# A change to a kernel

A Trainium2 kernel in raw Bass. Each change is traced through the code before it is run; then its result is given, and at the end why.

## The inputs

From the reference program:

~~~python
D_MODEL = 1024
BATCH = 1
SEQ = 512
DEPTH = 1
CHUNK = 64
GMLP_BLOCK = 128
GMLP_GROUPS = 8
GMLP_WIDTH = D_MODEL
GMLP_GROUP_WIDTH = GMLP_WIDTH // GMLP_GROUPS
HEAD_DIM = 64
N_HEADS = D_MODEL // HEAD_DIM
N_KV_HEADS = 4
WINDOW = 128
WINDOW_CHUNKS = WINDOW // CHUNK
ATTN_WIDTH = N_HEADS * HEAD_DIM
KV_WIDTH = N_KV_HEADS * HEAD_DIM
IN_SPLITS = (GMLP_WIDTH, GMLP_WIDTH, ATTN_WIDTH, KV_WIDTH, KV_WIDTH, D_MODEL, D_MODEL)
IN_WIDTH = sum(IN_SPLITS)
N_GROUPS = 4
EXPERTS_PER_GROUP = 8
N_EXPERTS = N_GROUPS * EXPERTS_PER_GROUP
TOP_K = 2
D_EXPERT = D_MODEL // 2
EPS = 1e-6
NEG_INF = -1e30
kernel_name = "hybrid_gmlp_swa_hmoe_block"
_drawn_inputs = setup_inputs
def setup_inputs(seed: int = 0) -> dict:
    key = jax.random.key(seed)
    ks = jax.random.split(key, 24)
    f32 = jnp.float32
    L = DEPTH
    def nrm(k, shape, scale):
        return jax.random.normal(k, shape, f32) * scale
    return {
        "x": nrm(ks[0], (BATCH, SEQ, D_MODEL), 1.0),
        "norm_mix_g": 1.0 + nrm(ks[1], (L, D_MODEL), 0.02),
        "w_in": nrm(ks[2], (L, D_MODEL, IN_WIDTH), D_MODEL ** -0.5),
        "gate_bias": nrm(ks[3], (L, 2 * D_MODEL), 0.1),
        "gmlp_ln_g": 1.0 + nrm(ks[4], (L, GMLP_WIDTH), 0.02),
        "gmlp_ln_b": nrm(ks[5], (L, GMLP_WIDTH), 0.02),
        "gmlp_w_s": nrm(ks[6], (L, GMLP_GROUPS, GMLP_BLOCK, GMLP_BLOCK), 0.5 * GMLP_BLOCK ** -0.5),
        "gmlp_b_s": 1.0 + nrm(ks[7], (L, GMLP_GROUPS, GMLP_BLOCK), 0.1),
        "attn_sinks": nrm(ks[8], (L, N_HEADS), 0.5),
        "w_branch_a": nrm(ks[9], (L, GMLP_WIDTH, D_MODEL), GMLP_WIDTH ** -0.5),
        "w_branch_b": nrm(ks[10], (L, ATTN_WIDTH, D_MODEL), ATTN_WIDTH ** -0.5),
        "w_out": nrm(ks[11], (L, D_MODEL, D_MODEL), D_MODEL ** -0.5),
        "norm_ffn_g": 1.0 + nrm(ks[12], (L, D_MODEL), 0.02),
        "w_router_group": nrm(ks[13], (L, D_MODEL, N_GROUPS), D_MODEL ** -0.5),
        "b_router_group": nrm(ks[14], (L, N_GROUPS), 0.01),
        "w_router_expert": nrm(ks[15], (L, D_MODEL, N_EXPERTS), D_MODEL ** -0.5),
        "b_router_expert": nrm(ks[16], (L, N_EXPERTS), 0.01),
        "w_gate": nrm(ks[17], (L, N_EXPERTS, D_MODEL, D_EXPERT), D_MODEL ** -0.5),
        "w_up": nrm(ks[18], (L, N_EXPERTS, D_MODEL, D_EXPERT), D_MODEL ** -0.5),
        "w_down": nrm(ks[19], (L, N_EXPERTS, D_EXPERT, D_MODEL), D_EXPERT ** -0.5),
        "norm_final_g": 1.0 + nrm(ks[20], (D_MODEL,), 0.02),
    }
def setup_inputs(seed=0):
    import zlib
    import numpy as np
    out = dict(_drawn_inputs(seed))
    spreads = {}
    factors = {'gmlp_ln_g': 3.913,
     'gmlp_ln_b': 4.912,
     'attn_sinks': 3.509,
     'b_router_group': 4.166,
     'b_router_expert': 3.314,
     'norm_final_g': 2.95}
    for name, (base, spread) in spreads.items():
        noise = np.random.default_rng([zlib.crc32(name.encode()), seed]).standard_normal(out[name].shape)
        drawn = base * np.exp(spread * noise) if base else spread * noise
        out[name] = __import__('jax').numpy.asarray(drawn.astype(out[name].dtype))
    for name, factor in factors.items():
        out[name] = (out[name] * factor).astype(out[name].dtype)
    return out
~~~

## The kernel

This version passes the check below. Parts that the changes do not touch are left out, as marked.

~~~python
from collections import namedtuple
from contextlib import ExitStack
import numpy as np
import concourse.bass as bass
from concourse import mybir
F32 = mybir.dt.float32
F32R = mybir.dt.float32r
BF16 = mybir.dt.bfloat16
I32 = mybir.dt.int32
ALU = mybir.AluOpType
ACT = mybir.ActivationFunctionType
AX = mybir.AxisListType
P = 128
# ... lines 14 to 17 left out
def build_block(nc, x, norm_mix_g, w_in, gate_bias, gmlp_ln_g, gmlp_ln_b, gmlp_w_s, gmlp_b_s,
# ... lines 19 to 21 left out
    _, SEQ, D = x.shape
# ... lines 23 to 29 left out
    REP = H // KVH
# ... lines 31 to 34 left out
    DE = w_gate.shape[3]
    FT = DE // P
# ... lines 37 to 51 left out
    ITERS = FIXED // 2 + HEAVY // 2 + RUNS
    LAST = ITERS - 1
# ... lines 54 to 60 left out
    assert HEAVY % (RUNS - 1) == HEAVY_RUN % 2 == OV_PAIRS % 4 == 0 and QUAD_ROUNDS[-1] == LAST
    assert GROUPS == KT == 8 and TT == 4 and KVH == 4 and REP == 4 and HD == ROWS == 64 and FT == 4
# ... lines 63 to 101 left out
    R = [at(f"R{u}", [P, 8 * DE], F32, kb) for u, kb in enumerate((0, 32, 48, 64, 16, 80, 144, 160))]
    first_gate = at("first_gate", [P, 8 * DE], F32, 8)
    gate_rest = at("gate_rest", [P, 2 * DE], F32, 200)
    first_down = [at(f"first_down{half}", [P, 4 * DE], F32, kb) for half, kb in enumerate((24, 136))]
# ... lines 106 to 110 left out
    y_hi = at("y_hi", [P, D], F32R, 136)
# ... lines 112 to 119 left out
    onehotT = [at(f"onehotT{b}", [P, SEQ], F32R, kb) for b, kb in enumerate((196, 206))]
    silu_g = at("silu_g", [P, DE], F32, 200)
    actT = at("actT", [P, FT, P], F32, 200)
    act_rows = at("act_rows", [P, FT, P], F32, 202)
# ... lines 124 to 129 left out
    result = at("result", [P, TT, D], F32, 32)
# ... lines 131 to 137 left out
    mean_sq, rstd, root_work = col(TT), col(TT), col(TT)
# ... lines 139 to 143 left out
    row_weight = [col(1) for _ in range(2)]
# ... lines 145 to 162 left out
    earlier = at("earlier", [P, P], BF16, 199)
# ... lines 164 to 173 left out
    with ctx:
        bank = [ctx.enter_context(nc.psum_tensor(f"bank{i}", [P, 512], F32)) for i in range(8)]
        def sem(name):
            return ctx.enter_context(nc.semaphore(name))
        WIDE, TALL = 4, 8
# ... lines 179 to 198 left out
        def tall(w, c0):
            add_unit(TALL, [(whole, w[:, c0:c0 + 256].rearrange("(k p) n -> p k n", p=P))])
# ... lines 201 to 225 left out
        x_loaded, x_reloaded = [sem(f"x_loaded{t}") for t in range(TT)], sem("x_reloaded")
        vecs_loaded = sem("vecs_loaded")
        consts_loaded, late_loaded = sem("consts_loaded"), sem("late_loaded")
        unit_loaded = [sem("unit_loaded0"), sem("unit_loaded1")]
        hi_split, lo_split = sem("hi_split"), sem("lo_split")
        half_used = sem("half_used")
        ident_made, iota_made, route_iotas_made = sem("ident_made"), sem("iota_made"), sem("route_iotas_made")
        vecs_psum = sem("vecs_psum")
        square_summed, vecs_ready = sem("square_summed"), sem("vecs_ready")
        eps_made, x_root_ready, x_normed, first_lo = (sem(n) for n in ("eps_made", "x_root_ready", "x_normed", "first_lo"))
        xnT_psum, xhi_ready, xnT_ready = (sem(n) for n in ("xnT_psum", "xhi_ready", "xnT_ready"))
        act_tile_done, act_tile_read = sem("act_tile_done"), sem("act_tile_read")
        dve_tile_done, gate_used = sem("dve_tile_done"), sem("gate_used")
        wsT_psum, wsT_ready, ln_ready = sem("wsT_psum"), sem("wsT_ready"), sem("ln_ready")
        va_psum, va_ready, kT_cleared = sem("va_psum"), sem("va_ready"), sem("kT_cleared")
        sv_done, sp_ready = sem("sv_done"), sem("sp_ready")
        alibi_ready, scores_done, scores_read, negmax_ready = (
            sem(n) for n in ("alibi_ready", "scores_done", "scores_read", "negmax_ready"))
        exp_done, probs_ready, turned, probsT_ready = (
            sem(n) for n in ("exp_done", "probs_ready", "turned", "probsT_ready"))
        pv_done, att_ready, merged_ready, h_ready = (
            sem(n) for n in ("pv_done", "att_ready", "merged_ready", "h_ready"))
        dve_step = sem("dve_step")
        hsq_summed, hg_ready, hgT_psum, hgT_a, hgT_b, rstd_ready = (
            sem(n) for n in ("hsq_summed", "hg_ready", "hgT_psum", "hgT_a", "hgT_b", "rstd_ready"))
        hn_hi_ready, hn_lo_ready = sem("hn_hi_ready"), sem("hn_lo_ready")
        router_scaled, logits_done, hgT_c = sem("router_scaled"), sem("logits_done"), sem("hgT_c")
        logits_ready = sem("logits_ready")
        route_sub, route_exp, picked_ready, choices_spread, ranks_done, routed = (
            sem(n) for n in ("route_sub", "route_exp", "picked_ready", "choices_spread", "ranks_done", "routed"))
        slot_loaded = [sem(f"slot_loaded{s}") for s in range(4)]
        over_slot_loaded = [sem(f"over_slot_loaded{s}") for s in range(4)]
        over_pair_free = sem("over_pair_free")
        Line = namedtuple("Line", "row_step onehot_ready pack_done pack_a pack_b gate_done up_done silu_ready rows_ready "
                          "rows_turned actT_ready y_left down_done y_hi_ready y_lo_ready weights_turned "
                          "row_weight_ready onehotT_ready spread_done h_added")
        main = Line(*(sem(name) for name in Line._fields))
        over = Line(*(sem("over_" + name) for name in Line._fields))
        ysq_summed, y_gained, out_stored = sem("ysq_summed"), sem("y_gained"), sem("out_stored")
        final_g_psum, final_g_ready = sem("final_g_psum"), sem("final_g_ready")
        y_mean_ready, y_root_ready = sem("y_mean_ready"), sem("y_root_ready")
        y_rstd_ready, last_spread = sem("y_rstd_ready"), sem("last_spread")
        result_low, result_high = sem("result_low"), sem("result_high")
# ... lines 269 to 275 stand in the diff
                    eng.wait_ge(half_used, c // 2 + 1)
                else:
                    eng.wait_ge(act_tile_done, 4 * (c // 2 + 1))
            elif c < GA:
                eng.wait_ge(act_tile_done, 8 + 2 * (c - Q + 1))
            elif c < WO:
                if (c - GA) % 2 == 0:
                    eng.wait_ge(act_tile_done, 28 + (c - GA) + 2)
                else:
                    eng.wait_ge(dve_tile_done, (c - GA) + 1)
            elif c % 2 == 0:
                eng.wait_ge(half_used, 3 + (c - WO) // 2)
            else:
# ... lines 289 to 302 stand in the diff
            ks = [step_at[i, m, a] for a in range(experts_of(i) // 2)]
            return [(k % 4, sum(PARTED.get(q, 32) for q in range(k % 4, k + 1, 4))) for k in ks]
        def over_slot(j, q, m):
            return [((3 * q + m) % 4, 32 * (3 * j + (3 * q + m) // 4 + 1))]
        STEPS = 2 * CHUNKS
        def step_of(n):
            return n // CHUNKS, n % CHUNKS
        block = ctx.enter_context(nc.Block())
        @block.sync
        def _(sp):
            def load_unit(c):
                if c >= 2:
# ... lines 315 to 320 left out
            def load_half(k, s, w, e, half):
                part = slice(half * 4 * DE, (half + 1) * 4 * DE)
                sp.dma_start(R[2 * (k % 4) + s][:, part].rearrange("p (a n) -> p a n", a=1),
                             w[0, bass.ds(e, 1), :, :].rearrange("a (p c) n -> p a (c n)", p=P)[:, :, part]
                             ).then_inc(slot_loaded[k % 4], 16)
            def load_step(slot, w, e0, e1, loaded=slot_loaded):
                for s, e in enumerate((e0, e1)):
# ... lines 328 to 372 left out
            def load_overflow():
                sp.wait_ge(routed, 1)
                n_over = sp.value_load(ov_count[0:1, 0:1], min_val=0, max_val=OV_TILES)
                with sp.If(n_over > 0):
                    with sp.Fori(0, OV_PAIRS // 4) as j:
                        for q in range(4):
# ... lines 379 to 382 left out
                            for m, w in enumerate((w_gate, w_up, w_down)):
                                load_step((3 * q + m) % 4, w, e0, e1, over_slot_loaded)
                    sp.wait_ge(over_pair_free, OV_PAIRS + 1)
            DONE = (main.gate_done, main.up_done, main.down_done)
            HALF_DONE = gate_half_done, up_half_done, down_half_done
            for i in range(1, ITERS):
# ... lines 389 to 397 left out
                for m, w in enumerate((w_gate, w_up, w_down)):
                    if i == 1 and m == 0:
                        continue
                    for a in range(n_e // 2):
# ... lines 402 to 415 left out
                            load_half(k, 1, w, e[1], 0)
                            sp.wait_ge(DONE[m4], i4 + 1)
                            if k in (5, 7, 10):
                                load_half(k, 0, w, e[0], 1)
                            if k == 4:
                                sp.dma_start(R[1][:, 4 * DE:6 * DE], flat(w, e[1])[:, 4 * DE:6 * DE]).then_inc(slot_loaded[0], 16)
                            else:
                                load_half(k, 1, w, e[1], 1)
                            continue
                        sp.wait_ge(DONE[m4], i4 + 1)
                        if k < LAST_STEPS[0]:
                            load_step(k % 4, w, chosen[2 * a], chosen[2 * a + 1])
# ... lines 428 to 444 stand in the diff
        def _(pool):
            pool.memset(ident[:, :], 0.0).then_inc(ident_made, 1)
            pool.wait_ge(ident_made, 1)
            pool.affine_select(out=ident[:, :], in_=ident[:, :], compare_op=ALU.not_equal, fill=1.0, base=0,
                               pattern=[[-1, P]], channel_multiplier=1).then_inc(ident_made, 1)
            pool.iota(dist_i[:, :], pattern=[[-1, P]], base=HD, channel_multiplier=1).then_inc(iota_made, 1)
            pool.wait_ge(att_ready, STEPS)
            pool.iota(row_iota[:, :], pattern=[[1, 2 * P]], base=0, channel_multiplier=0,
                      allow_small_or_imprecise_dtypes=True).then_inc(route_iotas_made, 1)
            pool.iota(expert_iota[:, :], pattern=[[1, NE]], base=0, channel_multiplier=0,
                      allow_small_or_imprecise_dtypes=True).then_inc(route_iotas_made, 1)
            pool.iota(first_row[:, :], pattern=[[ROWS, NE]], base=0, channel_multiplier=0,
# ... lines 457 to 473 left out
        def _(pe):
# ... lines 475 to 487 left out
            def wide_unit(c, kh, xT_hi, xT_lo, done, before_last=None):
# ... lines 489 to 491 left out
                for t in range(TT):
# ... lines 493 to 498 left out
                    for k in range(WIDE):
# ... lines 500 to 508 left out
                        first, last = (kh == 0 and k == 0), (kh == 1 and k == WIDE - 1)
                        pe.matmul(dst, xT_hi[:, kk, ts], w_h[:, k, :], start=first, stop=False)
                        pe.matmul(dst, xT_hi[:, kk, ts], w_l[:, k, :], start=False, stop=False)
                        mm = pe.matmul(dst, xT_lo[:, kk, ts], w_h[:, k, :], start=False, stop=last)
                    if kh == 1:
                        mm.then_inc(done, 1)
# ... lines 515 to 537 left out
            def tall_tile(c, m, dst, xT_hi, xT_lo, done):
# ... lines 539 to 546 left out
                mm.then_inc(done, 1)
# ... lines 548 to 550 left out
            def attention_slot(s):
                if s < STEPS:
                    pair, n = step_of(s)
# ... lines 554 to 560 left out
                    for r in range(REP):
                        for side in range(2):
                            mm = pe.matmul(bank[3 + s % 2][side * HD:(side + 1) * HD, r * P + lo:(r + 1) * P],
                                           qT[:, pair * REP + r, n * HD:(n + 1) * HD],
                                           kT[side][:, pair, (n - 1) * HD + lo:(n + 1) * HD], start=True, stop=True)
                    mm.then_inc(scores_done, 1)
                if 3 <= s < STEPS + 3:
                    pair, n = step_of(s - 3)
# ... lines 569 to 572 left out
                    for side in range(2):
                        kv = 2 * pair + side
# ... lines 575 to 693 left out
            def gather_first():
                def add_part(part, t, c):
                    last = part is hn_lo and t == TT - 1
                    mm = pe.matmul(bank[PACK_BANKS[c // 2]][:, (c % 2) * 2 * P:(c % 2 + 1) * 2 * P],
                                   part[:, t, c, :], onehot[:, t, :], start=(part is hn_hi and t == 0 and c % 2 == 0),
                                   stop=last, skip_group_check=True)
                    if last and c % 2 == 1:
# ... lines 701 to 719 left out
            def gather_rows(line, g):
                pe.wait_ge(line.onehot_ready, g)
                for c in range(KT):
                    for t in range(TT):
                        for part in (hn_hi, hn_lo):
                            mm = pe.matmul(bank[PACK_BANKS[c // 2]][:, (c % 2) * 2 * P:(c % 2 + 1) * 2 * P],
                                           part[:, t, c, :], onehot[:, t, :],
                                           start=(t == 0 and part is hn_hi), stop=(t == TT - 1 and part is hn_lo))
                    if c % 2 == 1:
                        mm.then_inc(line.pack_done, 1)
            def project(line, slots, odd, dst, done, packed=None, half_done=None, part_of=None):
# ... lines 731 to 743 left out
                mm.then_inc(done, 1)
# ... lines 745 to 752 left out
            def turn_rows(line, i):
                pe.wait_ge(line.rows_ready, i + 1)
                for c in range(FT):
                    mm = pe.transpose(bank[4][:, c * P:(c + 1) * P], act_rows[:, c, :], ident[:, :])
                mm.then_inc(line.rows_turned, 1)
            def project_down(line, slots, i, added, half_done=None):
# ... lines 759 to 763 left out
                dones = line.y_left, line.down_done
                if half_done is not None:
                    pe.wait_ge(spare_loaded, 48)
                    for c in range(FT):
                        for n in range(2):
                            for s in range(n_e):
                                w_s = R[5][:, c * D:(c + 1) * D] if s else first_down[c // 2][:, c % 2 * D:(c % 2 + 1) * D]
                                mm = pe.matmul(bank[5 + n][s * w:(s + 1) * w, :], actT[:, c, s * w:(s + 1) * w],
                                               w_s[:, n * 512:(n + 1) * 512],
                                               start=(c == 0), stop=(c == FT - 1))
                            if c == FT - 1:
                                mm.then_inc(dones[n], 1)
                        if c == FT // 2 - 1:
                            mm.then_inc(half_done, 1)
                    return
                for n, done in enumerate(dones):
                    if added is not None:
                        pe.wait_ge(line.h_added, added + n)
                    for c in range(FT):
                        for s in range(n_e):
                            mm = pe.matmul(bank[5 + n][s * w:(s + 1) * w, :], actT[:, c, s * w:(s + 1) * w],
                                           R[2 * slots[s // 2][0] + s % 2][:, c * D + n * 512:c * D + (n + 1) * 512],
                                           start=(c == 0), stop=(c == FT - 1))
                    mm.then_inc(done, 1)
# ... lines 788 to 795 stand in the diff
                                           start=(c == 0), stop=(c == FT - 1))
                        if c == FT - 1:
                            mm.then_inc(done, 1)
            def spread(line, i, n, odd):
                if n == 0:
                    pe.wait_ge(line.onehotT_ready, i + 1)
                    pe.wait_ge(line.y_lo_ready, 2 * i + 2)
                for t in range(TT):
                    if n == 1 and t == TT - 1:
                        pe.wait_ge(line.h_added, 8 * i + 1)
                    dst = bank[SPREAD_BANKS[n][t]][:, :]
                    pe.matmul(dst, onehotT[odd][:, t * P:(t + 1) * P], y_hi[:, n * 512:(n + 1) * 512], start=True, stop=False)
                    pe.matmul(dst, onehotT[odd][:, t * P:(t + 1) * P], y_lo[:, n * 512:(n + 1) * 512],
                              start=False, stop=True).then_inc(line.spread_done, 1)
            def start_final(j):
                n, t, b = FINAL[j]
                pe.matmul(bank[b][:, :], ident[:, :], h_tok[:, t, n * 512:(n + 1) * 512], start=True, stop=False)
            def high_final(j):
                n, t, b = FINAL[j]
                pe.matmul(bank[b][:, :], onehotT[LAST % 2][:, t * P:(t + 1) * P], y_hi[:, n * 512:(n + 1) * 512], start=False, stop=False)
            def low_final(j):
                n, t, b = FINAL[j]
                pe.matmul(bank[b][:, :], onehotT[LAST % 2][:, t * P:(t + 1) * P], y_lo[:, n * 512:(n + 1) * 512],
                          start=False, stop=True).then_inc(last_spread, 1)
# ... lines 820 to 823 left out
            for i in range(LAST):
# ... lines 825 to 849 left out
                project(main, slots_of(i, 0), odd, bank[0], main.gate_done, packed=None if odd else i + 1,
# ... lines 851 to 854 left out
                project(main, slots_of(i, 1), odd, bank[1], main.up_done, half_done=None if i else up_half_done)
# ... lines 856 to 867 left out
                project_down(main, slots_of(i, 2), i, 8 * (i - 1) + 3 if i else None, None if i else down_half_done)
                if odd:
                    pe.wait_ge(main.h_added, 8 * i)
                    gather_rows(main, i // 2 + 1)
            last, odd = LAST, LAST % 2
            pe.wait_ge(main.h_added, 8 * (last - 1))
            project(main, slots_of(last, 0), odd, bank[0], main.gate_done, packed=None if odd else last + 1)
            turn_weights(main, odd)
            for k in range(KT):
                mm = pe.matmul(bank[1 if k < 4 else 4][:, (k % 4) * P:(k % 4 + 1) * P],
                               final_gT[:, k:k + 1].to_broadcast([P, P]), ident[:, :], start=True, stop=True)
            mm.then_inc(final_g_psum, 1)
            spread(main, last - 1, 0, 1 - odd)
            pe.wait_ge(final_g_ready, 2)
            pe.wait_ge(main.silu_ready, last + 1)
# ... lines 883 to 917 stand in the diff
                      (vec_rows[KT:3 * KT, :], gate_bias[0].rearrange("(k p) -> k p", p=P)),
                      (vec_rows[3 * KT:4 * KT, :], norm_ffn_g[0].rearrange("(k p) -> k p", p=P)),
                      (vec_rows[4 * KT:5 * KT, :], norm_final_g.rearrange("(k p) -> k p", p=P))]
            for dst, src in consts:
                act.dma_start(dst, src).then_inc(vecs_loaded, 16)
            def split_hi(c):
                act.wait_ge(unit_loaded[c % 2], landed[c])
                if c >= 2:
                    wait_unit_used(act, c - 2)
                act.activation(whi[c % 2][:, :], raw[c % 2][:, :], ACT.Copy).then_inc(hi_split, 1)
            def start_unit(c):
                if c + 1 < UNITS:
# ... lines 930 to 935 left out
            def attention_slot(s):
                if 2 <= s < STEPS + 2:
# ... lines 938 to 942 left out
                    act.activation(probsT[s % 2][keys, :, :], bank[5 + s % 2][keys, :].rearrange("k (r q) -> k r q", r=REP),
                                   ACT.Copy).then_inc(probsT_ready, 1)
# ... lines 945 to 954 left out
            for t in range(TT):
                act.wait_ge(x_loaded[t], 16)
                act.activation(xn_tok[:, t, :], x_tok[:, t, :], ACT.Square, scale=float(D) ** -0.5,
# ... lines 958 to 964 left out
            for k in range(KT):
                act.wait_ge(xnT_psum, k + 1)
                act.activation(xnT_hi[:, k, :], bank[4 + k % 4][:, :], ACT.Copy, scale=mix_g[:, k:k + 1]).then_inc(xhi_ready, 1)
# ... lines 968 to 977 left out
            for c in range(Q, ZU):
                start_unit(c)
                for m in range(2):
# ... lines 981 to 984 left out
                    if 8 <= j < 10:
                        act.activation(kT[0][0:HD, j - 8, :], bank[j % 2][0:HD, :], ACT.Copy)
                        act.activation(kT[1][HD:P, j - 8, :], bank[j % 2][HD:P, :], ACT.Copy).then_inc(act_tile_read, 1)
                    else:
                        dst = qT[:, j, :] if j < 8 else vaT[:, j - 10, :]
                        act.activation(dst, bank[j % 2][:, :], ACT.Copy).then_inc(act_tile_read, 1)
# ... lines 991 to 997 left out
            for u in range(4):
                start_unit(GA + 2 * u)
                for m in range(2):
                    j = 2 * u + m
                    gate_tile(28 + j, ACT.Tanh, bias=gate_b[:, j:j + 1], scale=0.5)
# ... lines 1003 to 1006 left out
            for u in range(4):
                start_unit(GB + 2 * u)
                for m in range(2):
                    j = 2 * u + m
                    gate_tile(36 + j, ACT.Tanh, bias=gate_b[:, KT + j:KT + j + 1], scale=0.5)
# ... lines 1012 to 1014 left out
            def square_h(n, t):
# ... lines 1016 to 1018 left out
                act.activation(squares[:, :], h_tok[:, t, n * 512:(n + 1) * 512], ACT.Square, scale=float(D) ** -0.5,
                               accum_out=half_sq[:, TT * n + t:TT * n + t + 1]).then_inc(hsq_summed, 1)
            def copy_hgT(t, half):
                act.wait_ge(hgT_psum, t + 1)
                act.activation(hgT[t // 2][:, 4 * half:4 * half + 4, (t % 2) * P:(t % 2 + 1) * P],
                               bank[4 + 2 * (t % 2) + half][:, :].rearrange("p (c q) -> p c q", c=4),
                               ACT.Copy).then_inc(hgT_c if half else hgT_a, 1)
# ... lines 1026 to 1029 left out
            def scale_h(t):
                act.wait_ge(rstd_ready, t // 2 + 1)
                act.wait_ge(hg_ready, TT + t + 1)
                act.activation(hn_hi[:, t, :, :], hg[:, t, :, :], ACT.Copy, scale=rstd[:, t:t + 1]).then_inc(hn_hi_ready, 1)
# ... lines 1034 to 1042 left out
            scale_h(2)
            scale_h(3)
            act.wait_ge(route_sub, 1)
            act.activation(gexp[:, :, :], gexp[:, :, :], ACT.Exp).then_inc(route_exp, 1)
            act.wait_ge(route_sub, 2)
            act.activation(r4[5], r4[5], ACT.Exp).then_inc(route_exp, 1)
            def copy_pack(line, g):
                for c in (0, 4):
                    act.wait_ge(line.pack_done, 4 * g + c // 2 + 1)
                    act.activation(packT[:, c:c + 2, :], bank[PACK_BANKS[c // 2]][:, :].rearrange("p (c q) -> p c q", c=2),
                                   ACT.Copy).then_inc(line.pack_a, 1)
            def expert_pair(line, i, odd):
# ... lines 1055 to 1069 stand in the diff
                if i == OVER_AT:
                    n_over = act.value_load(ov_count[0:1, 0:1], min_val=0, max_val=OV_TILES)
                    with act.If(n_over > 0):
                        with act.Fori(0, OV_PAIRS // 2) as g:
                            copy_pack(over, g)
                            for odd in range(2):
                                expert_pair(over, 2 * g + odd, odd)
                        copy_pack(over, OV_PAIRS // 2)
                expert_pair(main, i, i % 2)
                if i % 2:
                    copy_pack(main, i // 2 + 1)
            act.wait_ge(main.gate_done, LAST + 1)
            act.activation(silu_g[:, :], bank[0][:, :], ACT.Silu).then_inc(main.silu_ready, 1)
            act.wait_ge(final_g_psum, 1)
# ... lines 1084 to 1090 stand in the diff
                act.activation(square_of[:, j, :], bank[b][:, :], ACT.Square, scale=float(D) ** -0.5,
                               accum_out=half_sq[:, TT * n + t:TT * n + t + 1]).then_inc(ysq_summed, 1)
            def root_y(pair):
                part = slice(2 * pair, 2 * pair + 2)
                act.wait_ge(y_mean_ready, pair + 1)
                act.activation(x_root[:, part], mean_sq[:, part], ACT.Sqrt).then_inc(y_root_ready, 1)
            def scale_y(j):
# ... lines 1098 to 1115 stand in the diff
            def then(instruction):
                instruction.then_inc(dve_step, 1)
                steps[0] += 1
                dve.wait_ge(dve_step, steps[0])
            def inverse_root(y, value, biased=False):
                if not biased:
                    then(dve.tensor_scalar(value, value, EPS, None, ALU.add))
                then(dve.tensor_scalar(y.bitcast(I32), value.bitcast(I32), -0.5, float(0x5F3759DF), ALU.mult, ALU.add))
                for _ in range(3):
                    work = root_work[:, 0:y.shape[1]]
                    then(dve.tensor_tensor(work, y, value, ALU.mult))
                    then(dve.scalar_tensor_tensor(out=work, in0=work, scalar=-0.5, in1=y, op0=ALU.mult, op1=ALU.mult))
# ... lines 1128 to 1138 left out
            def make_alibi():
# ... lines 1140 to 1144 left out
                for h in range(H):
                    pair, side, r = h // (2 * REP), h // REP % 2, h % REP
                    half = slice(side * HD, (side + 1) * HD)
                    last = dve.tensor_scalar(alibi[half, pair * REP + r, :], dist[half, :], -slopes[h], None, ALU.mult)
                last.then_inc(alibi_ready, 1)
                then(dve.tensor_scalar(gate_b, gate_b, 0.5, None, ALU.mult))
            def layernorm_stats():
                dve.wait_ge(consts_loaded, 16 * 6)
                for t in range(TT):
                    dve.wait_ge(act_tile_read, 4 + t + 1)
                    for n in range(2):
                        last = dve.bn_stats(ln_stats[:, t * 12 + n * 6:t * 12 + (n + 1) * 6],
                                            v_tok[:, t, n * 512:(n + 1) * 512])
                    then(last)
                    then(dve.bn_aggr(ln_mv[:, 2 * t:2 * t + 2], ln_stats[:, t * 12:(t + 1) * 12]))
                then(dve.tensor_copy(mean_sq, ln_mv.rearrange("p (t s) -> p t s", s=2)[:, :, 1]))
                inverse_root(rstd, mean_sq)
            def layernorm(t):
                row = v_tok[:, t, :]
                then(dve.tensor_scalar(row, row, ln_mv[:, 2 * t:2 * t + 1], rstd[:, t:t + 1], ALU.subtract, ALU.mult))
                then(dve.tensor_tensor(row, row, ln_g[:, :], ALU.mult))
                dve.tensor_tensor(row, row, ln_b[:, :], ALU.add).then_inc(ln_ready, 1)
            def attention_slot(s):
# ... lines 1168 to 1177 left out
                if s < STEPS:
                    pair, n = step_of(s)
# ... lines 1180 to 1185 left out
                    dve.scalar_tensor_tensor(
                        out=probs[s % 2][:, :, lo:], in0=bank[3 + s % 2][:, :].rearrange("q (r k) -> q r k", r=REP)[:, :, lo:],
                        scalar=SCALE, in1=alibi[:, pair * REP:(pair + 1) * REP, lo:], op0=ALU.mult,
                        op1=ALU.add).then_inc(scores_read, 1)
                    dve.wait_ge(scores_read, s + 1)
                    sink = sinks[:, REP * pair:REP * (pair + 1)]
# ... lines 1192 to 1195 left out
                if 3 <= s < STEPS + 3:
                    pair, n = step_of(s - 3)
                    dve.wait_ge(pv_done, s - 2)
                    src = bank[7][:, 0:REP * HD].rearrange("p (r q) -> p r q", q=HD)
                    hi = attT_hi[:, pair * REP:(pair + 1) * REP, n * HD:(n + 1) * HD]
                    lo = attT_lo[:, pair * REP:(pair + 1) * REP, n * HD:(n + 1) * HD]
# ... lines 1202 to 1207 left out
            for pair in range(2):
                part = slice(2 * pair, 2 * pair + 2)
                y, value, work = rstd[:, part], mean_sq[:, part], root_work[:, part]
                dve.wait_ge(x_root_ready, pair + 1)
                dve.tensor_scalar(value, value, EPS, None, ALU.add)
                then(dve.reciprocal(y, x_root[:, part]))
# ... lines 1214 to 1216 left out
                for t in range(2 * pair, 2 * pair + 2):
                    dve.tensor_scalar(xn_tok[:, t, :], x_tok[:, t, :], rstd[:, t:t + 1], None, ALU.mult).then_inc(x_normed, 1)
# ... lines 1219 to 1232 left out
            for c in range(ZV, Q):
# ... lines 1234 to 1237 left out
                if c == 1:
                    dve.wait_ge(wsT_psum, 1)
                    for g4 in range(2):
                        last = dve.tensor_copy(wsT[:, 4 * g4:4 * g4 + 4, :],
                                               bank[6 + g4][:, :].rearrange("p (g i) -> p g i", g=4))
                    then(last)
# ... lines 1244 to 1250 left out
            for c in range(ZU, GA):
                for m in range(2):
# ... lines 1253 to 1255 left out
                    if g == 0:
                        dve.wait_ge(va_psum, 1)
                        for j in range(2):
                            last = dve.tensor_copy(va_even[:, :, j * P:(j + 1) * P],
                                                   bank[6 + j][:, :].rearrange("p (t c) -> p t c", t=TT))
                        last.then_inc(va_ready, 1)
                        dve.wait_ge(va_psum, 2)
                        for j in range(2):
                            last = dve.tensor_copy(va_odd[:, :, j * P:(j + 1) * P],
                                                   bank[4 + j][:, 0:(TT - 1) * P].rearrange("p (t c) -> p t c", t=TT - 1))
                        last.then_inc(va_ready, 1)
# ... lines 1267 to 1309 left out
            def add_h(n, t):
                dve.wait_ge(dve_tile_done, 16 + 4 * n + t + 1)
                part = h_tok[:, t, n * 512:(n + 1) * 512]
                dve.tensor_tensor(part, bank[t][:, :], part, ALU.add).then_inc(h_ready, 1)
# ... lines 1314 to 1335 left out
            def norm_h(pair):
                part = slice(2 * pair, 2 * pair + 2)
                dve.wait_ge(hsq_summed, TT + 2 * pair + 2)
                then(dve.tensor_tensor(mean_sq[:, part], half_sq[:, part],
                                       half_sq[:, TT + 2 * pair:TT + 2 * pair + 2], ALU.add))
                inverse_root(rstd[:, part], mean_sq[:, part])
# ... lines 1342 to 1355 left out
            def low_h(t):
                dve.wait_ge(hn_hi_ready, t + 1)
                dve.scalar_tensor_tensor(out=hn_lo[:, t, :, :], in0=hg[:, t, :, :], scalar=rstd[:, t:t + 1],
# ... lines 1359 to 1367 left out
            for t in range(TT):
                dve.wait_ge(logits_done, t + 1)
                dve.scalar_tensor_tensor(out=logits[:, t, :], in0=bank[t][:, 0:NR], scalar=rstd[:, t:t + 1], in1=b_router[:, :],
# ... lines 1371 to 1526 left out
                then(dve.tensor_tensor(ov_cmp[:, :, :], sums[0:1, :].unsqueeze(1).to_broadcast([1, OV_TILES, NE]),
                                       ov_iota[:, 0:OV_TILES].unsqueeze(2).to_broadcast([1, OV_TILES, NE]), ALU.is_le))
                then(dve.tensor_reduce(ov_id[:, 0:OV_TILES], ov_cmp[:, :, :], AX.X, ALU.add))
                then(dve.tensor_scalar(ov_id[:, 0:OV_TILES], ov_id[:, 0:OV_TILES], float(NE - 1), None, ALU.min))
                then(dve.tensor_copy(ov_expert[:, :], ov_id[:, 0:OV_TILES]))
                dve.tensor_copy(ov_count[:, :], sums[0:1, NE - 1:NE]).then_inc(routed, 1)
            def row_weights(line, i, odd):
                dve.wait_ge(line.weights_turned, i + 1)
                dve.tensor_reduce(row_weight[odd], bank[7][:, :], AX.X, ALU.add).then_inc(line.row_weight_ready, 1)
                dve.tensor_scalar(onehotT[odd][:, :], bank[7][:, :], 0.0, None, ALU.is_gt).then_inc(line.onehotT_ready, 1)
            def act_on_rows(line, i):
                dve.wait_ge(line.silu_ready, i + 1)
                dve.wait_ge(line.up_done, i + 1)
# ... lines 1540 to 1548 stand in the diff
                                             op1=ALU.subtract).then_inc(line.y_lo_ready, 1)
            def add_rows(line, i):
                for n in range(2):
                    for t in range(TT):
                        dve.wait_ge(line.spread_done, 8 * i + TT * n + t + 1)
                        part = h_tok[:, t, n * 512:(n + 1) * 512]
                        dve.tensor_tensor(part, bank[SPREAD_BANKS[n][t]][:, :], part, ALU.add).then_inc(line.h_added, 1)
            AHEAD = 2.0 * P * (GATHERS - OVER_AT // 2 - 1)
            copy_pack(main, 0)
            for i in range(LAST):
                if i == 0:
                    first_group_weights()
                    sort_experts()
                if i == OVER_AT:
# ... lines 1563 to 1566 left out
                    with dve.If(n_over > 0):
# ... lines 1568 to 1570 left out
                        with dve.Fori(0, OV_PAIRS // 2) as g:
                            make_onehot(over, g + 1, 13 * g + 1)
                            copy_pack(over, g)
                            for odd in range(2):
# ... lines 1575 to 1577 left out
                                low_y(over, o, odd)
# ... lines 1579 to 1588 left out
                act_on_rows(main, i)
                if i == 0:
                    final_rows()
                elif i != OVER_AT:
                    if i > 1:
                        dve.wait_ge(main.h_added, 8 * (i - 1))
                    add_rows(main, i - 1)
                low_y(main, i, i % 2)
                if i % 2:
                    copy_pack(main, i // 2 + 1)
            row_weights(main, LAST, LAST % 2)
            dve.wait_ge(main.h_added, 8 * (LAST - 1))
# ... lines 1601 to 1615 stand in the diff
            def final_rstd(pair):
                part = slice(2 * pair, 2 * pair + 2)
                y, value, work = rstd[:, part], mean_sq[:, part], root_work[:, part]
                dve.wait_ge(y_root_ready, pair + 1)
                then(dve.reciprocal(y, x_root[:, part]))
                then(dve.tensor_tensor(work, y, value, ALU.mult))
                then(dve.scalar_tensor_tensor(out=work, in0=work, scalar=-0.5, in1=y, op0=ALU.mult, op1=ALU.mult))
                dve.scalar_tensor_tensor(out=y, in0=work, scalar=1.5, in1=y, op0=ALU.add, op1=ALU.mult).then_inc(y_rstd_ready, 1)
                dve.wait_ge(y_rstd_ready, pair + 1)
            def finish_y(j):
                n, t, b = FINAL[j]
                dve.scalar_tensor_tensor(out=result[:, t, n * 512:(n + 1) * 512], in0=bank[b][:, :], scalar=rstd[:, t:t + 1],
                                         in1=final_g[:, n * 512:(n + 1) * 512], op0=ALU.mult,
                                         op1=ALU.mult).then_inc(result_low, 1)
# ... lines 1630 to 1645 stand in the diff
        "norm_final_g"]
def kernel(**inputs):
    import concourse.bacc as bacc
    from concourse.bass_utils import run_bass_kernel_spmd
    nc = bacc.Bacc("TRN2", target_bir_lowering=False, num_devices=1, dynamic_dma_scratch_size=4096)
    arrays, args = {}, []
    for name in _INS:
        a = np.ascontiguousarray(inputs[name])
        arrays[name] = a
        args.append(nc.dram_tensor(name, a.shape, mybir.dt.from_np(a.dtype), kind="ExternalInput").ap())
    shape = arrays["x"].shape
    args.append(nc.dram_tensor("out", shape, F32, kind="ExternalOutput").ap())
# ... lines 1658 to 1660 left out
~~~

## The check

Each version is built for the chip and then run in the instruction-level simulator with its race detector on. The run must end, and the outputs must be finite and agree with the reference within bounds. A version can fail by a data race, a semaphore race, a deadlock, NaN or inf, wrong values, a read of memory that it has not written, or a refusal by the build. The simulator fills memory that was never written with NaN and refuses most reads of bytes that still belong to an earlier tile.

## Change 1, to the kernel above

~~~diff
--- before.py
+++ after.py
@@ -269,7 +269,7 @@
         ranks_read, first_onehot, first_weights = sem("ranks_read"), sem("first_onehot"), sem("first_weights")
         ordered, spare_loaded = sem("ordered"), sem("spare_loaded")
         gate_half_done, up_half_done, down_half_done = (sem(f"{name}_half_done") for name in ("gate", "up", "down"))
-        last_loaded = [sem(f"last_loaded{c}") for c in range(3)]
+        last_loaded = [sem(f"last_loaded{c}") for c in range(4)]
         def wait_unit_used(eng, c):
             if c < Q:
                 if c % 2 == 0:
@@ -289,14 +289,14 @@
                 eng.wait_ge(dve_tile_done, 16 + 4 * ((c - WO) // 2 + 1))
         PACK_BANKS = (2, 3, 7, 4)
         SPREAD_BANKS = ((2, 3, 5, 6), (7, 0, 1, 2))
-        FINAL = ((0, 0, 2), (0, 1, 3), (1, 0, 0), (1, 1, 7), (0, 2, 1), (1, 2, 4), (0, 3, 5), (1, 3, 6))
+        FINAL = ((0, 0, 2), (0, 1, 3), (0, 2, 0), (0, 3, 1), (1, 0, 7), (1, 1, 4), (1, 2, 5), (1, 3, 6))
         def experts_of(i):
             return 4 if i in QUAD_ROUNDS else 2
         steps = [(i, m, a) for i in range(ITERS) for m in range(3) for a in range(experts_of(i) // 2)]
         step_at = {key: k for k, key in enumerate(steps)}
         STEPS_DONE = len(steps)
         LAST_STEPS = (STEPS_DONE - 2, STEPS_DONE - 1)
-        LAST_ROWS = ((0, 2), (2, 3), (3, 4))
+        LAST_PARTS = ((0, 2, 0, 2), (2, 4, 0, 1), (2, 3, 1, 2), (3, 4, 1, 2))
         assert STEPS_DONE % 4 == 0
         PARTED = {0: 48, 4: 48, 5: 64, 6: 64, 7: 64, 10: 64}
         def slots_of(i, m):
@@ -428,17 +428,16 @@
                             continue
                         if k == LAST_STEPS[0]:
                             continue
-                        for part, (c0, c1) in enumerate(LAST_ROWS):
+                        for part, (c0, c1, n0, n1) in enumerate(LAST_PARTS):
                             for s in range(4):
                                 sp.dma_start(R[2 * (LAST_STEPS[s // 2] % 4) + s % 2][:, :]
-                                             .rearrange("p (a c n) -> p a c n", a=1, c=FT)[:, :, c0:c1, :],
+                                             .rearrange("p (a c n) -> p a c n", a=1, c=FT)[:, :, c0:c1, n0 * 512:n1 * 512],
                                              w_down[0, bass.ds(chosen[s], 1), :, :]
-                                             .rearrange("a (p c) n -> p a c n", p=P)[:, :, c0:c1, :]
+                                             .rearrange("a (p c) n -> p a c n", p=P)[:, :, c0:c1, n0 * 512:n1 * 512]
                                              ).then_inc(last_loaded[part], 16)
             for t in range(TT):
-                sp.wait_ge(result_low, (1, 2, 3, 5)[t])
-                if t in (1, 2):
-                    sp.wait_ge(result_high, t)
+                sp.wait_ge(result_low, t + 1)
+                sp.wait_ge(result_high, t + 1)
                 sp.dma_start(out[0, t * P:(t + 1) * P, :], result[:, t, :]).then_inc(out_stored, 16)
             sp.wait_ge(out_stored, 16 * TT)
         @block.gpsimd
@@ -788,8 +787,9 @@
             def project_last_down(slots, part):
                 pe.wait_ge(last_loaded[part], 64)
                 w = P // 4
-                for c in range(*LAST_ROWS[part]):
-                    for n, done in enumerate((main.y_left, main.down_done)):
+                c0, c1, n0, n1 = LAST_PARTS[part]
+                for c in range(c0, c1):
+                    for n, done in ((0, main.y_left), (1, main.down_done))[n0:n1]:
                         for s in range(4):
                             mm = pe.matmul(bank[5 + n][s * w:(s + 1) * w, :], actT[:, c, s * w:(s + 1) * w],
                                            R[2 * slots[s // 2][0] + s % 2][:, c * D + n * 512:c * D + (n + 1) * 512],
@@ -883,35 +883,33 @@
             pe.wait_ge(main.onehotT_ready, last + 1)
             spread(main, last - 1, 1, 1 - odd)
             pe.wait_ge(main.h_added, 8 * last)
-            for j in range(4):
+            for j in (0, 1, 2, 4):
                 start_final(j)
             project(main, slots_of(last, 1), odd, bank[1], main.up_done)
             turn_rows(main, last)
-            start_final(4)
+            start_final(3)
             pe.wait_ge(main.actT_ready, last + 1)
             project_last_down(slots_of(last, 2), 0)
             start_final(5)
             project_last_down(slots_of(last, 2), 1)
             project_last_down(slots_of(last, 2), 2)
             pe.wait_ge(main.y_hi_ready, 2 * last + 1)
-            for j in (0, 1, 4):
+            for j in range(4):
                 high_final(j)
             pe.wait_ge(main.y_lo_ready, 2 * last + 1)
-            low_final(0)
-            low_final(1)
+            for j in range(4):
+                low_final(j)
+            project_last_down(slots_of(last, 2), 3)
+            start_final(6)
             pe.wait_ge(main.y_hi_ready, 2 * last + 2)
-            high_final(2)
-            high_final(3)
+            for j in range(4, 7):
+                high_final(j)
             pe.wait_ge(main.y_lo_ready, 2 * last + 2)
-            low_final(2)
-            low_final(3)
-            low_final(4)
-            high_final(5)
-            low_final(5)
-            for j in range(6, 8):
-                start_final(j)
-                high_final(j)
+            for j in range(4, 7):
                 low_final(j)
+            start_final(7)
+            high_final(7)
+            low_final(7)
         @block.scalar
         def _(act):
             consts = [(vec_rows[0:KT, :], norm_mix_g[0].rearrange("(k p) -> k p", p=P)),
@@ -1055,15 +1053,19 @@
                 act.wait_ge(line.gate_done, i + 1)
                 act.activation(silu_g[:, :], bank[0][:, :], ACT.Silu).then_inc(line.silu_ready, 1)
                 turn_and_scale(line, i, odd)
-            def turn_and_scale(line, i, odd):
+            def copy_actT(line, i):
                 act.wait_ge(line.rows_turned, i + 1)
                 act.activation(actT[:, :, :], bank[4][:, :].rearrange("p (c q) -> p c q", c=FT),
                                ACT.Copy).then_inc(line.actT_ready, 1)
+            def high_y(line, i, odd, n):
+                act.wait_ge((line.y_left, line.down_done)[n], i + 1)
+                act.activation(y_hi[:, n * 512:(n + 1) * 512], bank[5 + n][:, :], ACT.Copy,
+                               scale=row_weight[odd]).then_inc(line.y_hi_ready, 1)
+            def turn_and_scale(line, i, odd):
+                copy_actT(line, i)
                 act.wait_ge(line.row_weight_ready, i + 1)
-                for n, done in enumerate((line.y_left, line.down_done)):
-                    act.wait_ge(done, i + 1)
-                    act.activation(y_hi[:, n * 512:(n + 1) * 512], bank[5 + n][:, :], ACT.Copy,
-                                   scale=row_weight[odd]).then_inc(line.y_hi_ready, 1)
+                for n in range(2):
+                    high_y(line, i, odd, n)
             act.wait_ge(h_ready, 8)
             copy_pack(main, 0)
             for i in range(LAST):
@@ -1084,7 +1086,9 @@
             for n in range(2):
                 act.activation(final_g[:, n * 512:(n + 1) * 512], bank[1 + 3 * n][:, :], ACT.Copy).then_inc(final_g_ready, 1)
             act.activation(x_root[:, 0:1], eps_col, ACT.Sqrt)
-            turn_and_scale(main, LAST, LAST % 2)
+            copy_actT(main, LAST)
+            act.wait_ge(main.row_weight_ready, LAST + 1)
+            high_y(main, LAST, LAST % 2, 0)
             def square_y(j):
                 n, t, b = FINAL[j]
                 act.wait_ge(last_spread, j + 1)
@@ -1098,18 +1102,19 @@
                 n, t, b = FINAL[j]
                 half = result[:, t, n * 512:(n + 1) * 512]
                 act.activation(half, half, ACT.Copy, scale=rstd[:, t:t + 1]).then_inc(result_high, 1)
-            for j in range(5):
+            square_y(0)
+            square_y(1)
+            high_y(main, LAST, LAST % 2, 1)
+            for j in range(2, 7):
                 square_y(j)
             root_y(0)
-            for j in range(5, 8):
-                square_y(j)
-            act.wait_ge(y_rstd_ready, 1)
-            act.wait_ge(y_gained, 2)
-            scale_y(1)
+            square_y(7)
             root_y(1)
-            act.wait_ge(y_rstd_ready, 2)
             act.wait_ge(y_gained, 4)
-            scale_y(4)
+            for pair in range(2):
+                act.wait_ge(y_rstd_ready, pair + 1)
+                for t in (2 * pair, 2 * pair + 1):
+                    scale_y(t)
         @block.vector
         def _(dve):
             steps = [0]
@@ -1540,9 +1545,9 @@
                 dve.tensor_tensor(act_rows[:, :, :].rearrange("q c p -> q p c"),
                                   silu_g[:, :].rearrange("q (p c) -> q p c", c=FT),
                                   bank[1][:, :].rearrange("q (p c) -> q p c", c=FT), ALU.mult).then_inc(line.rows_ready, 1)
-            def low_y(line, i, odd):
+            def low_y(line, i, odd, halves=(0, 1)):
                 dve.wait_ge(line.row_weight_ready, i + 1)
-                for n in range(2):
+                for n in halves:
                     dve.wait_ge(line.y_hi_ready, 2 * i + n + 1)
                     dve.scalar_tensor_tensor(out=y_lo[:, n * 512:(n + 1) * 512], in0=bank[5 + n][:, :], scalar=row_weight[odd],
                                              in1=y_hi[:, n * 512:(n + 1) * 512].bitcast(F32), op0=ALU.mult,
@@ -1601,15 +1606,15 @@
             add_rows(main, LAST - 1)
             dve.wait_ge(main.h_added, 8 * LAST)
             act_on_rows(main, LAST)
-            low_y(main, LAST, LAST % 2)
+            low_y(main, LAST, LAST % 2, (0,))
             def gain_y(j):
                 n, t, b = FINAL[j]
-                dve.wait_ge(ysq_summed, j + 1)
+                dve.wait_ge(last_spread, j + 1)
                 dve.tensor_tensor(result[:, t, n * 512:(n + 1) * 512], bank[b][:, :], final_g[:, n * 512:(n + 1) * 512],
                                   ALU.mult).then_inc(y_gained, 1)
             def final_mean(pair):
                 part = slice(2 * pair, 2 * pair + 2)
-                dve.wait_ge(ysq_summed, 4 * pair + 4)
+                dve.wait_ge(ysq_summed, 6 + 2 * pair)
                 dve.scalar_tensor_tensor(out=mean_sq[:, part], in0=half_sq[:, part], scalar=EPS,
                                          in1=half_sq[:, TT + 2 * pair:TT + 2 * pair + 2], op0=ALU.add,
                                          op1=ALU.add).then_inc(y_mean_ready, 1)
@@ -1630,16 +1635,16 @@
             dve.wait_ge(final_g_ready, 2)
             for j in range(3):
                 gain_y(j)
+            low_y(main, LAST, LAST % 2, (1,))
+            gain_y(3)
             final_mean(0)
             final_rstd(0)
-            dve.wait_ge(y_gained, 3)
-            dve.tensor_scalar(result[:, 0, :], result[:, 0, :], rstd[:, 0:1], None, ALU.mult).then_inc(result_low, 1)
-            finish_y(3)
+            finish_y(4)
             final_mean(1)
-            gain_y(4)
+            finish_y(5)
             final_rstd(1)
-            for j in range(5, 8):
-                finish_y(j)
+            finish_y(6)
+            finish_y(7)
 _INS = ["x", "norm_mix_g", "w_in", "gate_bias", "gmlp_ln_g", "gmlp_ln_b", "gmlp_w_s", "gmlp_b_s",
         "attn_sinks", "w_branch_a", "w_branch_b", "w_out", "norm_ffn_g", "w_router_group",
         "b_router_group", "w_router_expert", "b_router_expert", "w_gate", "w_up", "w_down",
~~~

### Trace

1. Hunks in order.
- `last_loaded` grows from 3 to 4 semaphores.
- `FINAL` is reordered: j0..3 are n=0, t=0..3 in banks 2,3,0,1; j4..7 are n=1, t=0..3 in banks 7,4,5,6.
- `LAST_ROWS` becomes `LAST_PARTS` (c0,c1,n0,n1), four parts.
- SP: the last `w_down` loads are sliced by column half; each store waits `result_low >= t+1` and `result_high >= t+1`.
- `project_last_down` loops over the part's c and n; banks 5, 6; `y_left`, `down_done`.
- PE tail: new order of `start_final`, `high_final`, `low_final`; part 3 moves after `low_final(0..3)`.
- ACT: `turn_and_scale` is split into `copy_actT` and `high_y`.
- ACT tail: `high_y(..., 0)` early, `high_y(..., 1)` after `square_y(1)`; new order of squares, roots, `scale_y`.
- DVE: `low_y` gains `halves`; `gain_y` waits `last_spread` in place of `ysq_summed`; `final_mean` waits `6 + 2 * pair`; new tail order.

2. Loads. Do the parts cover c 0..3 and both halves once? Part 0 is c0,1 with n0,1; part 1 is c2,3 with n0; part 2 is c2 with n1; part 3 is c3 with n1. All eight (c,n) cells appear once. Each part has four DMAs of 16 on its own semaphore, and PE waits `last_loaded[part], 64`. The last dimension is a contiguous run of 512 or 1024 fp32. Count and coverage agree.

3. Down projection. `start=(c == 0)` falls in part 0 for banks 5 and 6. `y_left` is incremented at c=3, n=0 in part 1, and `down_done` at c=3, n=1 in part 3, each once, reaching `LAST + 1`. Between part 2 and part 3, PE writes banks 2,3,0,1 only, so no start matmul clears bank 6's bits mid-group. `start_final(5)` writes bank 4 after `actT_ready >= last+1`, which ACT's read of bank 4 raises.

4. Early starts. `start_final` for j=0,1,2,4 writes banks 2,3,0,7 after `h_added >= 8*last` and `silu_ready >= last+1`: the same four banks as the old j0..3, under the same waits. `start_final(3)` writes bank 1 after `turn_rows`, whose `rows_ready` wait follows DVE's read of `bank[1]`. That write is ordered.

5. Reuse of banks 5 and 6. `start_final(6)` writes bank 5. Its readers are ACT's `high_y(0)` and DVE's `low_y(0)`; PE has waited `y_hi_ready >= 2*last+1` and `y_lo_ready >= 2*last+1`, both raised by those reads. `start_final(7)` writes bank 6 after `y_hi_ready` and `y_lo_ready >= 2*last+2`. In `low_y`, DVE reads `bank[5+n]` only after `y_hi_ready`, so ACT and DVE take turns on those banks. Both reuses hold.

6. Is there a cycle? PE runs `low_final(0..3)` with only the n=0 halves, giving `last_spread` = 4, then part 3 gives `down_done`. ACT: `square_y(0)`, `square_y(1)` need `last_spread` 1, 2; `high_y(1)` needs `down_done`; both arrive. DVE: `gain_y(0..2)` need `last_spread` 1..3; `low_y(1)` needs `y_hi_ready = 2*LAST+2`; then PE finishes j4..7 and `last_spread` reaches 8. `final_mean(0)` waits `ysq_summed >= 6`, met after `square_y(5)`; ACT's `root_y(0)` comes after `square_y(6)` and waits `y_mean_ready >= 1`, which arrives. `final_mean(1)` waits 8, met by `square_y(7)` directly after `root_y(0)`. `root_y(1)` waits `y_mean_ready >= 2`; DVE reaches `final_mean(1)` after `final_rstd(0)`, which needs only `root_y(0)`. `y_gained` reaches 4, `y_rstd_ready` 2. No wait is left unmet.

7. Statistics. `half_sq` column is `TT*n+t`, now equal to j. Pair 0 needs columns 0,1,4,5: done at count 6. Pair 1 needs 2,3,6,7: done at count 8. `finish_y(4)` and `finish_y(5)` use `rstd` columns 0,1 after `final_rstd(0)`, which ends with `dve.wait_ge(y_rstd_ready, pair + 1)`; `finish_y(6)`, `(7)` follow `final_rstd(1)`. `scale_y(t)` uses `FINAL[t] = (0, t, ·)`, the left half of row t, after `y_gained >= 4` and `y_rstd_ready`. The indices match.

8. `finish_y` against ACT's squares. `finish_y(4)` reads bank 7 and `finish_y(5)` bank 4 after `ysq_summed >= 6` and `>= 8` respectively; `finish_y(6)` and `(7)` read banks 5, 6 after `>= 8`. ACT's reads of those banks are complete, and through `last_spread` so are PE's writes.

9. Stores. Row t needs `finish_y(4+t)` (`result_low` = t+1) and `scale_y(t)` (`result_high` = t+1). Each semaphore has one producer engine in the order t=0..3, and both reach 4. The waits name the right writers.

10. `gain_y` against `square_y`. Before, `dve.wait_ge(ysq_summed, j + 1)` held DVE's read of `bank[b]` until ACT's `Square` of the same bank had completed. Now the line is `dve.wait_ge(last_spread, j + 1)`, and `square_y` has `act.wait_ge(last_spread, j + 1)`. Does anything else keep the two readers apart?
- j=0, bank 2: ACT is free after `high_y(0)` and sits on `last_spread >= 1`. DVE is free after `low_y(0)` and `final_g_ready >= 2`, and sits on the same count. One increment from `low_final(0)` releases both, and both read `bank[2][:, :]`, all 128 partitions and 512 columns.
- j=1, bank 3, and j=2, bank 0: DVE has waited on nothing that `square_y(1)` or `square_y(2)` raises.
- j=3, bank 1: `gain_y(3)` follows `low_y(1)`, which waits for `high_y(1)`. ACT runs `square_y(2)` and `square_y(3)` right after `high_y(1)`, so its read of bank 1 can overlap DVE's.
The first `ysq_summed` wait on DVE is in `final_mean(0)`, after all four gains, and ACT's `y_gained` wait comes after all squares. The Trainium skill's page "PSUM — Partial Sum Buffer" states that any two of TensorE, ScalarE and VectorE on one bank and quadrant at once raise `PSUM_COLLISION`, a ScalarE read against a VectorE read included, and that colliding readers mostly get wrong data. The kernel is raw Bass, so only written semaphores order these reads. The pair is unordered on every schedule, first on bank 2.

11. A second edge: part 3's new place. `gain_y` writes `result`, at offset 32 with 16 KiB per partition, the offset of `R[1]`. `gain_y(0..2)` now run while part 3's matmuls may still read `R`. Since `STEPS_DONE % 4 == 0`, the last steps use slots 2 and 3, hence `R[4..7]` at 16, 80, 144, 160, each 8·DE·4 = 16 KiB. `R[4]` spans 16..32 and ends where `result` begins; the others lie above 48. No overlap with those weights. The placement of `square_of` is in lines left out.

12. Weighing. Loads, accumulation groups, counts, indices and stores close, and no wait cycle exists. The data of each bank is ordered after PE for both readers, so values in a simulator would be right if the conflict went unflagged; that is the remaining chance of a pass. The one fault is structural: ACT's `square_y(0)` and DVE's `gain_y(0)` read bank 2 on the same `last_spread` count with no order between them, repeated for banks 3, 0 and 1. The forecast is a PSUM bank conflict reported as a data race, first at j=0.

Verdict before the run: it fails with a data race (chance of passing: 14 in 100).

### Result

The version failed with a data race.

~~~text
PsumBankConflict: PSUM bank conflict (core 0): Activation READ(bank2) and the earlier DVE READ(bank2) both use PSUM bank 2, partitions 0-31, and nothing orders them: the earlier instruction is DVE instruction #781 and engine Activation is only synchronized with DVE instructions through #780.
Prior Instruction I-8279 : DVE TensorTensor wait:S[last_spread]>=1 out=[dt.float32@result_130_set:[[4096, 128], [1, 512]]] in=[dt.float32@bank2_set:[[512, 128], [1, 512]], dt.float32@final_g_129_set:[[1024, 128], [1, 512]]] op=AluOpType.mult  update:S[y_gained]++1
Current Instruction I-6457 : ACT Activation wait:S[last_spread]>=1 out=[dt.float32@square_of_131_set:[[4096, 128], [1, 512]], dt.float32@small_91_set+60:[[220, 128], [1, 1]]] in=[dt.float32@bank2_set:[[512, 128], [1, 512]], 0, 0.03125, 0] func=ActivationFunctionType.Square  update:S[ysq_summed]++1
~~~

## Trying a fix

Step 10 found this. DVE #781 is `gain_y(0)`, ACT I-6457 is `square_y(0)`; both wait `last_spread>=1` and read bank 2, and ACT is synchronized only through DVE #780. Restoring the `ysq_summed` wait in `gain_y` orders all four bank pairs.

~~~diff
--- before.py
+++ after.py
@@ -1610,5 +1610,5 @@
             def gain_y(j):
                 n, t, b = FINAL[j]
-                dve.wait_ge(last_spread, j + 1)
+                dve.wait_ge(ysq_summed, j + 1)
                 dve.tensor_tensor(result[:, t, n * 512:(n + 1) * 512], bank[b][:, :], final_g[:, n * 512:(n + 1) * 512],
                                   ALU.mult).then_inc(y_gained, 1)
~~~

Each gain now follows the square of its bank, and that square follows PE. No cycle arises: `square_y(2)` and `square_y(3)` need `high_y` of half 1, whose `down_done` comes without `low_y` of half 1. The later reads in `finish_y` are already covered by counts 6 and 8. The remaining risk is `square_of`, whose placement is left out: its first two blocks are now written before part 3 reads its weights, an overlap the first fault could have hidden. Chance of passing: 83 in 100.

The patched version passed the check.

The run confirms that the restored wait removes the reported conflict and that no deadlock or second fault follows, the `square_of` risk included; the patched version was not run on a chip. The patch cures the fault. It gives up the change's early `gain_y`, which could start on `last_spread` alone. By reading, `square_y` could wait on `y_gained` for the first four tiles instead. The try puts the first two blocks of `square_of` before part 3's reads of its weights; in fact no wait orders those two squares against part 3's matmuls, so they may also overlap.

## Why change 1 failed

The rule comes from the Trainium skill, "PSUM — Partial Sum Buffer", and the message agrees: two engines on one bank and quadrant must be ordered, a ScalarE read against a VectorE read included. Before the change, `gain_y` waited on the semaphore that the `Square` raises on completion. On a chip the fault matters wherever the two reads overlap: the page reports `PSUM_COLLISION` and mostly wrong data for colliding readers.

The trace in hindsight. The forecast was right, and step 10 decided it. The result settles the doubt in step 12: the checker does flag a read against a read on one bank. The failing run does not show the further pairs on banks 3, 0 and 1; the restored wait orders them in the patched version. Step 11 left the placement of `square_of` to left-out lines; the patched version's pass shows no fault there.

To carry over. When a wait before a PSUM read is moved from another reader's semaphore to the matmul's semaphore, list every engine that uses that bank and check that semaphores still order each pair of accesses by two engines to one quadrant of it; two reads conflict too, and raw Bass adds no wait for them.
